# A change to a kernel

A Trainium2 kernel in Tile. Each change is traced through the code before it is run; then its result is given, and at the end why.

## The inputs

From the reference program:

~~~python
D_MODEL = 1024
BATCH = 1
SEQ = 1024
DEPTH = 1
PLE_DIM = 256
W_CONV = D_MODEL
CONV_GROUPS = 8
CONV_K = 31
HG_HEAD_DIM = 128
W_HGRN = D_MODEL
HG_HEADS = W_HGRN // HG_HEAD_DIM
W_MIX = W_CONV + W_HGRN
CHUNK = 64
EPS = 1e-6
W_IN_COLS = 3 * W_CONV + 4 * W_HGRN
_first_inputs = first_inputs
_narrow_inputs = first_inputs
Q_BLOCK = 128
MAX_STREAM_OFFSET = 4096
D_RNN = D_MODEL
LRU_BLOCK_W = 256
LRU_BLOCKS = D_RNN // LRU_BLOCK_W
CONV_W = 4
LRU_C = 8.0
MLA_HEADS = 16
V_HEAD = D_MODEL // MLA_HEADS
QK_NOPE = 64
QK_ROPE = 32
QK_HEAD = QK_NOPE + QK_ROPE
Q_LORA = 768
KV_LORA = 256
ROPE_THETA = 10000.0
N_BRANCH = 2
IN_SPLITS = (D_RNN, D_RNN, Q_LORA, KV_LORA, QK_ROPE, N_BRANCH * D_MODEL)
D_IN = sum(IN_SPLITS)
N_GROUPS = 4
EXPERTS_PER_GROUP = 8
N_EXPERTS = N_GROUPS * EXPERTS_PER_GROUP
TOP_K = 2
D_EXPERT = 256
MOE_BLOCK = 128
_drawn_inputs = setup_inputs
def setup_inputs(seed=0):
    out = dict(first_inputs(seed))
    for name, value in second_inputs(seed + 1).items():
        if name != "x":
            out[name + "_2"] = value
    return out
def setup_inputs(seed=0):
    import zlib
    import numpy as np
    out = dict(_drawn_inputs(seed))
    spreads = {}
    factors = {'norm_mix_g_2': 8.0,
     'w_in_2': 2.791,
     'conv_w_2': 22.648,
     'conv_b_2': 64.0,
     'lru_wa_2': 64.0,
     'lru_ba_2': 64.0,
     'lru_wx_2': 64.0,
     'lru_bx_2': 64.0,
     'lru_lambda_2': 64.0,
     'q_a_g_2': 8.0,
     'w_uq_2': 8.0,
     'kv_a_g_2': 8.0,
     'w_ukv_2': 8.0,
     'q_norm_g_2': 8.0,
     'k_norm_g_2': 8.0,
     'w_out_2': 2.752,
     'norm_ffn_g_2': 8.0,
     'router_group_w_2': 6.4,
     'router_group_b_2': 64.0,
     'router_expert_w_2': 6.262,
     'router_expert_b_2': 55.729,
     'w_gate_2': 5.892,
     'w_up_2': 5.533,
     'w_down_2': 5.532}
    for name, (base, spread) in spreads.items():
        noise = np.random.default_rng([zlib.crc32(name.encode()), seed]).standard_normal(out[name].shape)
        drawn = base * np.exp(spread * noise) if base else spread * noise
        out[name] = __import__('jax').numpy.asarray(drawn.astype(out[name].dtype))
    for name, factor in factors.items():
        out[name] = (out[name] * factor).astype(out[name].dtype)
    return out
~~~

## The kernel

This version passes the check below. Parts that the changes do not touch are left out, as marked.

~~~python
import math
from contextlib import ExitStack
import concourse.bass as bass
import concourse.tile as tile
from concourse import mybir
F32 = mybir.dt.float32
F32R = mybir.dt.float32r
BF = mybir.dt.bfloat16
I32 = mybir.dt.int32
AF = mybir.ActivationFunctionType
OP = mybir.AluOpType
AX = mybir.AxisListType
PSUM = bass.MemoryType.PSUM
DRAM = bass.MemoryType.DRAM
T = 1024
D = 1024
EPS = 1e-6
NT = T // 128
KD = D // 128
TAPS = 31
PAD = TAPS - 1
VECS = [("ln_g", 8), ("conv_w", 8 * TAPS), ("conv_b", 8), ("cn_g", 8), ("cn_b", 8), ("b_pw2", 8), ("lb", 16),
        ("on_g", 8), ("pe_g", 8), ("mix_g", 8), ("cw2", 32), ("cb2", 8), ("ba", 8), ("bx", 8), ("lam", 8),
        ("qa_g", 6), ("kva_g", 2), ("qn_g", 1), ("kn_g", 1), ("ffn_g", 8)]
VOFF = {}
# ... lines 26 to 29 left out
NV = _o
def b32(x):
    return x.bitcast(F32)
class Ctx:
    pass
def setup(tc, ctx, ins):
    nc = tc.nc
    g = Ctx()
    g.tc, g.nc, g.ins = tc, nc, ins
    pool = lambda name, bufs=1, **k: ctx.enter_context(tc.tile_pool(name=name, bufs=bufs, **k))
# ... lines 40 to 42 left out
    g.ps = pool("ps", space=PSUM)
    g.dram = pool("dram", space=DRAM)
    c = g.cst
    g.ident = c.tile([128, 128], F32, name="ident")
    one = c.tile([128, 128], F32, name="one")
# ... lines 48 to 50 left out
    g.one = one
    g.ones1 = one[:, 0:1]
    g.vec = c.tile([128, NV], F32, name="vec")
    nc.sync.dma_start(g.vec, ins["vecs"])
    g.mhalf = c.tile([128, 64], F32, name="mhalf")
    nc.vector.memset(g.mhalf, -0.5)
    return g
def V(g, name, i, n=1):
    return g.vec[:, VOFF[name] + i:VOFF[name] + i + n]
def pm(g):
    return g.ps.tile([128, 512], F32, name="pm", tag="pm", bufs=3)
def pa(g):
    return g.ps.tile([128, 2, 512], F32, name="pa", tag="pa", bufs=2)
def pg(g, *shape):
    return g.ps.tile([128, *shape], F32, name="pg", tag="pg", bufs=1)
def rstd(g, out, ss, inv_n, n):
    nc = g.nc
    t = g.wp.tile([128, 64], F32, name="rst", tag="rst", bufs=4)
    nc.gpsimd.tensor_scalar(t[:, :n], ss, inv_n, EPS, op0=OP.mult, op1=OP.add)
    nc.gpsimd.tensor_tensor(out, t[:, :n], g.mhalf[:, :n], op=OP.pow)
def split_psum(g, h, l, src, scale=None):
    nc = g.nc
    if scale is None:
        nc.scalar.activation(h, src, AF.Copy)
        nc.vector.tensor_tensor(l, src, b32(h), op=OP.subtract)
    else:
        nc.scalar.activation(h, src, AF.Copy, scale=scale)
        nc.vector.scalar_tensor_tensor(l, src, scale, b32(h), op0=OP.mult, op1=OP.subtract)
def piece(g, ap, a, b):
    nc = g.nc
    pool, braw, bufs = g.W
    raw = pool.tile([128, a, b], F32, name="wr", tag="wr", bufs=braw)
    h = pool.tile([128, a, b], F32R, name="wh", tag="wh", bufs=bufs)
    l = pool.tile([128, a, b], F32R, name="wl", tag="wl", bufs=bufs)
    nc.sync.dma_start(raw, ap)
    nc.scalar.activation(h, raw, AF.Copy)
    nc.vector.tensor_tensor(l, raw, b32(h), op=OP.subtract)
    return h, l
def mm3(nc, out, lh, ll, rh, rl, first, last):
    nc.tensor.matmul(out, lh, rh, start=first, stop=False)
    nc.tensor.matmul(out, lh, rl, start=False, stop=False)
    nc.tensor.matmul(out, ll, rh, start=False, stop=last)
def flat(ps):
    return ps.rearrange("p a b -> p (a b)")
def bcol(i):
    return slice((i % 4) * 128, (i % 4) * 128 + 128)
def tcol(i):
    return slice(i * 128, i * 128 + 128)
HALF = (slice(0, 512), slice(512, 1024))
def normed(g, x, sq, ss, n, gain=None):
    nc = g.nc
    nc.scalar.activation(sq, x, AF.Square, accum_out=ss[:, 0:1])
    rstd(g, ss[:, 1:2], ss[:, 0:1], 1.0 / D, 1)
    if gain is None:
        nc.vector.tensor_scalar(n, x, ss[:, 1:2], None, op0=OP.mult)
    else:
        nc.vector.scalar_tensor_tensor(n, x, ss[:, 1:2], gain, op0=OP.mult, op1=OP.mult)
def transposed(g, ns, gname, oh, ol):
    nc = g.nc
    for k in range(KD):
        if k % 2 == 0:
            p2 = pa(g)
        p = p2[:, k % 2]
        for i in range(4):
            nc.tensor.transpose(p[:, tcol(i)], ns[i][:, tcol(k)], g.ident)
        split_psum(g, oh(k), ol(k), p, V(g, gname, k))
def phase_a(g, u, gp):
    nc, tc, ins = g.nc, g.tc, g.ins
    uh, ul = u
    def z(col, evac):
        wh, wl = piece(g, ins["w_in"][col], KD, 128)
        for s in HALF:
            p = pm(g)
            for k in range(KD):
                mm3(nc, p, wh[:, k], wl[:, k], uh[:, k, s], ul[:, k, s], k == 0, k == KD - 1)
            now, behind[:] = list(behind), []
            evac(p, s)
            for f in now:
                f()
    behind = []
    with ExitStack() as ctx:
        pool = lambda name, bufs=1, **k: ctx.enter_context(tc.tile_pool(name=name, bufs=bufs, **k))
        cp = pool("cp")
        hp = lambda name, bufs=1: cp.tile([128, T], F32, name=name, tag="h" + name, bufs=bufs)
        c3 = lambda a: a.rearrange("p (c t) -> p c t", t=128)
        lb0, lb1 = V(g, "lb", 0, 8), V(g, "lb", 8, 8)
        lt = cp.tile([128, 6, 8], F32, name="lt")
        nc.vector.tensor_tensor(lt[:, 0], lb0, lb1, op=OP.max)
        nc.vector.tensor_tensor(lt[:, 1], lb0, lt[:, 0], op=OP.subtract)
        nc.vector.tensor_tensor(lt[:, 2], lb1, lt[:, 0], op=OP.subtract)
        nc.scalar.activation(lt[:, 1:3], lt[:, 1:3], AF.Exp)
        nc.vector.tensor_tensor(lt[:, 3], lt[:, 1], lt[:, 2], op=OP.add)
        nc.vector.reciprocal(lt[:, 3], lt[:, 3])
        nc.vector.tensor_tensor(lt[:, 4], lt[:, 1], lt[:, 3], op=OP.mult)
        nc.vector.tensor_scalar(lt[:, 5], lt[:, 4], -1.0, 1.0, op0=OP.mult, op1=OP.add)
        lb, omlb = lt[:, 4], lt[:, 5]
        masks = {}
        for m in (1, 2, 4, 8, 16, 32, 64):
            mk = cp.tile([128, 64 // m, m], F32, name=f"mk{m}")
# ... lines 150 to 154 left out
        cen = cp.tile([128, 128], F32, name="cen")
        nc.vector.tensor_scalar(cen, g.ident, -1.0 / 128, None, op0=OP.add)
        TAGS = (("qe", 2), ("ke", 2), ("vv", 2), ("at", 1))
        for grp in range(2):
            ns = []
            for i in range(4):
                t = grp * 4 + i
                x = hp(*TAGS[(i // 2) % 2])
                nc.sync.dma_start(x, ins["x"][tcol(t), :])
                sq = hp("kt")
                ss = cp.tile([128, 2], F32, name="ss", tag="nss", bufs=4)
                n = hp(*(("f", 2), ("q", 1), ("vT", 1), ("st", 1))[i])
                normed(g, x, sq, ss, n)
                ns.append(n)
            transposed(g, ns, "ln_g", lambda k: uh[:, k, HALF[grp]], lambda k: ul[:, k, HALF[grp]])
        vs, heads = {}, {}
        def conv_in(i):
            sg = cp.tile([128, T], F32, name="sg", tag="sg", bufs=1)
            z(C_GLU[i], lambda p, s: nc.scalar.activation(sg[:, s], p, AF.Sigmoid))
            v = vs[i] = cp.tile([128, PAD + T], F32, name="v", tag="v", bufs=2)
            nc.gpsimd.memset(v[:, :PAD], 0.0)
            z(C_VAL[i], lambda p, s: nc.vector.tensor_tensor(v[:, PAD + s.start:PAD + s.stop], p, sg[:, s], op=OP.mult))
        def conv(i):
            v = vs.pop(i)
            acc = cp.tile([128, T], F32, name="acc", tag="acc", bufs=1)
            w = V(g, "conv_w", i * TAPS, TAPS)
            nc.vector.tensor_scalar(acc, v[:, PAD:], w[:, PAD:PAD + 1], V(g, "conv_b", i), op0=OP.mult, op1=OP.add)
            for j in range(PAD):
                nc.vector.scalar_tensor_tensor(acc, v[:, j:j + T], w[:, j:j + 1], acc, op0=OP.mult, op1=OP.add)
            pc = pa(g)
            for h in range(2):
                nc.tensor.matmul(pc[:, h, :], cen, acc[:, HALF[h]], start=True, stop=True)
            pc = flat(pc)
            y = cp.tile([128, T], F32, name="y", tag="y", bufs=1)
            nc.scalar.activation(y, pc, AF.Copy)
            sq = cp.tile([128, T], F32, name="sqc", tag="sqc", bufs=1)
            nc.scalar.activation(sq, pc, AF.Square)
            pv = pg(g, 8)
            for t in range(NT):
                nc.tensor.matmul(pv[:, t:t + 1], sq[:, tcol(t)], g.ones1, start=True, stop=True)
            rv = cp.tile([128, 16], F32, name="rv", tag="rv", bufs=2)
            nc.vector.tensor_copy(rv[:, 8:], pv)
            rstd(g, rv[:, :8], rv[:, 8:], 1.0 / 128, 8)
            def out():
                pr = pa(g)
                for t in range(NT):
                    nc.tensor.transpose(pr[:, t // 4, bcol(t)], rv[:, t:t + 1].to_broadcast([128, 128]), g.ident)
                nc.vector.tensor_tensor(y, y, flat(pr), op=OP.mult)
                nc.vector.tensor_scalar(y, y, V(g, "cn_g", i), V(g, "cn_b", i), op0=OP.mult, op1=OP.add)
                sg = cp.tile([128, T], F32, name="sgc", tag="sqc", bufs=1)
                nc.scalar.activation(sg, y, AF.Sigmoid)
                nc.vector.tensor_tensor(y, y, sg, op=OP.mult)
                nc.sync.dma_start(g.cn[i], y)
            behind.append(out)
        def head_in(i):
            f, ke, q, qe = hp("f", 2), hp("ke", 2), hp("q"), hp("qe", 2)
            def ev_f(p, s):
                nc.scalar.activation(f[:, s], p, AF.Sigmoid)
                nc.scalar.activation(ke[:, s], p, AF.Sigmoid, scale=-1.0)
            z(C_F[i], ev_f)
            nc.vector.tensor_scalar(f, f, omlb[:, i:i + 1], lb[:, i:i + 1], op0=OP.mult, op1=OP.add)
            nc.vector.tensor_scalar(ke, ke, omlb[:, i:i + 1], None, op0=OP.mult)
            def ev_q(p, s):
                nc.scalar.activation(q[:, s], p, AF.Sigmoid)
                nc.vector.tensor_tensor(q[:, s], p, q[:, s], op=OP.mult)
            z(C_Q[i], ev_q)
            nc.vector.tensor_tensor(qe, q, f, op=OP.mult)
            nc.vector.tensor_tensor(q, q, ke, op=OP.mult)
            pd = pg(g, 8)
            for c in range(NT):
                nc.tensor.matmul(pd[:, c:c + 1], q[:, tcol(c)], g.ones1, start=True, stop=True)
            dg = cp.tile([128, 8], F32, name="dg", tag="dg", bufs=2)
            nc.vector.tensor_copy(dg, pd)
            vT, v = hp("vT"), hp("vv", 2)
            def ev_i(p, s):
                nc.scalar.activation(vT[:, s], p, AF.Copy)
                def turned():
                    pt = pm(g)
                    for c in range(s.start // 128, s.stop // 128):
                        nc.tensor.transpose(pt[:, bcol(c)], vT[:, tcol(c)], g.ident)
                    nc.scalar.activation(v[:, s], pt, AF.Copy)
                behind.append(turned)
            z(C_I[i], ev_i)
            heads[i] = f, ke, qe, dg, v
        def head(i):
            f, ke, qe, dg, v = heads.pop(i)
            at = hp("at")
            nc.gpsimd.affine_select(c3(at), dg[:, :, None].to_broadcast([128, 8, 128]), pattern=[[0, 8], [-1, 128]],
                                    compare_op=OP.is_equal, fill=0.0, base=0, channel_multiplier=1)
            pr = {1: f}
            for m in (1, 2, 4, 8, 16, 32, 64):
                np_ = 64 // m
                pgm = pg(g, 8, 64)
                qr = c3(qe).rearrange("p c (a two b) -> p c a two b", two=2, b=m)
                for c in range(NT):
                    nc.tensor.matmul(pgm[:, c, :].rearrange("p (a b) -> p a b", b=m), ke[:, tcol(c)],
                                     qr[:, c, :, 1, :], start=True, stop=True)
                ar = c3(at).rearrange("p c (a two b) -> p c a two b", two=2, b=m)
                nc.vector.copy_predicated(ar[:, :, :, 1, :],
                                          masks[m][:, None, :, :].to_broadcast([128, 8, np_, m]).bitcast(I32),
                                          pgm.rearrange("p c (a b) -> p c a b", b=m))
                a = pr[m].rearrange("p (a two) -> p a two", two=2)
                n2 = T // (2 * m)
                qf = qe.rearrange("p (a two b) -> p a two b", two=2, b=m)
                kf = ke.rearrange("p (a two b) -> p a two b", two=2, b=m)
                nc.vector.tensor_tensor(qf[:, :, 1, :], qf[:, :, 1, :], a[:, :, 0, None].to_broadcast([128, n2, m]), op=OP.mult)
                nc.vector.tensor_tensor(kf[:, :, 0, :], kf[:, :, 0, :], a[:, :, 1, None].to_broadcast([128, n2, m]), op=OP.mult)
                nx = cp.tile([128, n2], F32, name=f"pr{m}", tag=f"pr{m}", bufs=1)
# ... lines 263 to 284 left out
            ss = cp.tile([128, 16], F32, name="hss", tag="hss", bufs=2)
            nc.vector.tensor_reduce(ss[:, 8:], c3(sq), axis=AX.X, op=OP.add)
            rstd(g, ss[:, :8], ss[:, 8:], 1.0 / 128, 8)
            o = hp("st")
            nc.vector.tensor_tensor(c3(o), c3(po), ss[:, :8, None].to_broadcast([128, 8, 128]), op=OP.mult)
            gz = hp("gz")
            def ev_g(p, s):
                nc.scalar.activation(gz[:, s], p, AF.Sigmoid)
                nc.vector.tensor_tensor(gz[:, s], p, gz[:, s], op=OP.mult)
            z(C_G[i], ev_g)
            def out():
                pt = pa(g)
                for c in range(NT):
                    nc.tensor.transpose(pt[:, c // 4, bcol(c)], o[:, tcol(c)], g.ident)
                nc.vector.scalar_tensor_tensor(gz, flat(pt), V(g, "on_g", i), gz, op0=OP.mult, op1=OP.mult)
                nc.sync.dma_start(g.yh[i], gz)
            behind.append(out)
        def flush():
            while behind:
                behind.pop(0)()
        head_in(0)
        conv_in(0)
        for i in range(8):
            if i < 7:
                head_in(i + 1)
                conv_in(i + 1)
            else:
                flush()
            head(i)
            conv(i)
        flush()
    for i in range(8):
        def ev(p, s):
            gt = gp.tile([128, 512], F32, name="gt", tag="gt", bufs=2)
            nc.scalar.activation(gt, p, AF.Sigmoid)
            nc.vector.tensor_tensor(gt, p, gt, op=OP.mult)
            nc.sync.dma_start(g.gt[i][:, s], gt)
        z(C_GATE[i], ev)
def load_split(g, pool, src, h, l, tag="xe", bufs=4):
    nc = g.nc
    r = pool.tile([128, T], F32, name="lsr", tag=tag, bufs=bufs)
    nc.sync.dma_start(r, src)
    nc.scalar.activation(h, r, AF.Copy)
    nc.vector.tensor_tensor(l, r, b32(h), op=OP.subtract)
def gemm_tm(g, w, act, kk, evac):
    nc = g.nc
    for nh in range(2):
        pcs = [piece(g, w[nh, q], 2, 512) for q in range(kk // 2)]
        for t in range(NT):
            p = pm(g)
            for k in range(kk):
                h, l = pcs[k // 2]
                mm3(nc, p, *act(k, t), h[:, k % 2], l[:, k % 2], k == 0, k == kk - 1)
            evac(t, nh, p)
def tok(ap, tp, nh):
    return ap[tp * 256:tp * 256 + 256, HALF[nh]].rearrange("(b p) n -> p b n", p=128)
def paired(g, pool, src, fn, after=None):
    cur = {}
    def evac(t, nh, p):
        if t % 2 == 0:
            cur[0] = pool.tile([128, 2, 512], F32, name="xe", tag="xe", bufs=4)
            if src is not None:
                g.nc.sync.dma_start(cur[0], tok(src, t // 2, nh))
        fn(cur[0][:, t % 2], t, nh, p)
        if after is not None and t % 2:
            after(cur[0], t // 2, nh)
    return evac
def nt_tile(ntp):
    return [ntp.tile([128, KD, 512], F32R, name=f"nt{s}", tag=f"nt{s}", bufs=2) for s in "hl"]
def phase_a2(g, ap, tp):
    nc, ins = g.nc, g.ins
    parts = []
    for i in range(8):
        h = ap.tile([128, T], F32R, name="ah", tag="ah", bufs=8)
        l = ap.tile([128, T], F32R, name="al", tag="al", bufs=8)
        load_split(g, tp, g.yh[i], h, l)
        parts.append((h, l))
    gemm_tm(g, ins["w_out_b"], lambda k, t: [x[:, tcol(t)] for x in parts[k]], KD,
            paired(g, tp, ins["x"], lambda x, t, nh, p: nc.vector.tensor_tensor(x, p, x, op=OP.add),
                   lambda x, tp_, nh: nc.sync.dma_start(tok(g.hp, tp_, nh), x)))
def conv_parts(g, chp, tp):
    parts = []
    for i in range(8):
        h = chp.tile([128, T], F32R, name="ch", tag="ch", bufs=8)
        l = chp.tile([128, T], F32R, name="cl", tag="cl", bufs=8)
        load_split(g, tp, g.cn[i], h, l)
        parts.append((h, l))
    return parts
def phase_pw2(g, parts, yc, tp):
    nc, ins = g.nc, g.ins
    for c in range(8):
        if c % 4 == 0:
            pcs = [piece(g, ins["w_pw2"][c // 4, q], 2, 512) for q in range(4)]
        gt = tp.tile([128, T], F32, name="gt", tag="xe", bufs=4)
# ... lines 379 to 390 left out
def phase_b(g, yc, ntp):
    nc, tc, ins = g.nc, g.tc, g.ins
    with ExitStack() as ctx:
        pool = lambda name, bufs=1, **k: ctx.enter_context(tc.tile_pool(name=name, bufs=bufs, **k))
        bp = pool("b")
        h = bp.tile([128, NT, D], F32, name="h")
        fg = bp.tile([128, D], F32, name="fg")
# ... lines 398 to 402 left out
        for k in range(2):
            ph = bp.tile([128, T], F32R, name=f"ph{k}")
            pl = bp.tile([128, T], F32R, name=f"pl{k}")
            load_split(g, bp, ins["pT"][k], ph, pl)
            pt.append((ph, pl))
        def norm(grp, gname):
            ns = []
            for i in range(4):
                sq = bp.tile([128, D], F32, name="sq", tag="sq", bufs=1)
                ss = bp.tile([128, 2], F32, name="ss", tag="nss", bufs=8)
                n = bp.tile([128, D], F32, name="n", tag="xe", bufs=4)
                normed(g, h[:, grp * 4 + i], sq, ss, n)
                ns.append(n)
            u = nt_tile(ntp)
            transposed(g, ns, gname, lambda k: u[0][:, k], lambda k: u[1][:, k])
            return u
# ... lines 419 to 423 left out
        def add_gate(x, t, nh, p):
            gt = bp.tile([128, 512], F32, name="gt", tag="gt", bufs=2)
            nc.scalar.activation(gt, p, AF.Sigmoid)
            nc.vector.tensor_tensor(gt, x, gt, op=OP.mult)
            nc.vector.tensor_tensor(h[:, t, HALF[nh]], h[:, t, HALF[nh]], gt, op=OP.add)
        gemm_tm(g, ins["w_pg"], sel(nt), KD, paired(g, bp, g.pe, add_gate))
        un = []
        for grp in range(2):
            for i in range(4):
                t = grp * 4 + i
                sq = bp.tile([128, D], F32, name="sq", tag="sq", bufs=1)
                ss = bp.tile([128, 2], F32, name="ss", tag="nss", bufs=8)
# ... lines 436 to 439 left out
def projector(g, un):
    nc = g.nc
    def proj(col, evac, m=128):
        wh, wl = piece(g, g.ins["w_in2"][col], KD, 128)
        for half in range(2):
            ah, al = un[half]
            p = pm(g)
            for k in range(KD):
                mm3(nc, p[:m], wh[:, k, :m], wl[:, k, :m], ah[:, k], al[:, k], k == 0, k == KD - 1)
            evac(p, HALF[half])
    return proj
def phase_c1(g, proj):
    nc, tc, ins = g.nc, g.tc, g.ins
    with ExitStack() as ctx:
        cp = ctx.enter_context(tc.tile_pool(name="c1", bufs=1))
        sp = cp.tile([128, 8, 8], F32, name="sp")
# ... lines 456 to 473 left out
        w4 = lambda name, bufs=2, dt=F32: cp.tile([128, T], dt, name=name, tag=name, bufs=bufs)
        def conv_in(blk):
            r = []
            for j in range(2):
                i = blk * 2 + j
                xp = cp.tile([128, 3 + T], F32, name="xp", tag="xp", bufs=2)
                nc.gpsimd.memset(xp[:, :3], 0.0)
                proj(C2_X[i], lambda p, s: nc.scalar.activation(xp[:, 3 + s.start:3 + s.stop], p, AF.Copy))
                a = w4("xa", 3)
                w = V(g, "cw2", i * 4, 4)
                nc.vector.tensor_scalar(a, xp[:, 3:], w[:, 3:4], V(g, "cb2", i), op0=OP.mult, op1=OP.add)
                for t in range(3):
                    nc.vector.scalar_tensor_tensor(a, xp[:, t:t + T], w[:, t:t + 1], a, op0=OP.mult, op1=OP.add)
                h, l = w4("xh", dt=F32R), w4("xl", dt=F32R)
                nc.scalar.activation(h, a, AF.Copy)
                nc.vector.tensor_tensor(l, a, b32(h), op=OP.subtract)
                r.append((a, h, l))
            return r
        def gates(blk, xs):
            ws = [piece(g, ins[n][blk], 2, 256) for n in ("wa", "wx")]
            rs, gi = [], []
# ... lines 495 to 531 left out
        xs = conv_in(0)
# ... lines 533 to 537 left out
def phase_c2(g, proj, qc, kvc, small):
    nc, tc = g.nc, g.tc
    with ExitStack() as ctx:
        cp = ctx.enter_context(tc.tile_pool(name="c2", bufs=1))
        rope_tables(g, cp, small)
        kp = cp.tile([128, T], F32, name="kp")
# ... lines 544 to 547 left out
        kt = cp.tile([128, 3, 8, 32], F32, name="kt")
# ... lines 549 to 552 left out
        st = small["st"]
        for nm, cs in (("kv", (6, 7)), ("q", range(6))):
            pv = pg(g, 6, 8)
            for c in cs:
                o, k, gn = (qc, c, V(g, "qa_g", c)) if c < 6 else (kvc, c - 6, V(g, "kva_g", c - 6))
                sq = cp.tile([128, T], F32, name="sq", tag="sq", bufs=2)
                def ev(p, s):
                    nc.scalar.activation(sq[:, s], p, AF.Square)
                    split_psum(g, o[0][:, k, s], o[1][:, k, s], p, gn)
# ... lines 562 to 571 left out
def rope(g, pool, out, x, tab, shape, eng=None):
    nc = g.nc
    eng = eng or nc.vector
    x1, x2 = x[..., 0:16], x[..., 16:32]
    c1, s2, s1, c2 = tab
    ta = pool.tile(shape, F32, name="ra", tag="ra", bufs=1)
    tb = pool.tile(shape, F32, name="rb", tag="rb", bufs=1)
    eng.tensor_tensor(ta, x1, c1, op=OP.mult)
    eng.tensor_tensor(tb, x2, s2, op=OP.mult)
    eng.tensor_tensor(tb, ta, tb, op=OP.subtract)
    eng.tensor_tensor(ta, x1, s1, op=OP.mult)
# ... lines 583 to 585 left out
FREQ = [float.fromhex(x) for x in (
# ... lines 587 to 591 left out
def rope_tables(g, pool, small):
    nc, ins = g.nc, g.ins
    assert abs(sum(PI2) - 2 * math.pi) < 1e-13
    pi = pool.tile([128, 8], I32, name="posi")
    nc.sync.dma_start(pi, ins["pos"])
    pf = pool.tile([128, 8], F32, name="posf")
    nc.vector.tensor_copy(pf, pi)
    ang = pool.tile([128, 8, 16], F32, name="ang")
    for i in range(16):
        nc.vector.tensor_scalar(ang[:, :, i], pf, FREQ[i], None, op0=OP.mult)
    n = pool.tile([128, 8, 16], F32, name="angn")
# ... lines 603 to 612 left out
    for nm, src in (("tq", "qn_row"), ("tk", "kn_row")):
        gr = pool.tile([128, 32], F32, name="gr" + nm)
        nc.sync.dma_start(gr, ins[src][None, :].to_broadcast([128, 32]))
        tab = []
        for j, (a, o) in enumerate(((n, 0), (ang, 16), (ang, 0), (n, 16))):
            t = small["pool"].tile([128, 8, 16], F32, name=f"{nm}{j}")
# ... lines 619 to 621 left out
def phase_d1(g, qc, kvc, small, other):
    nc, tc, ins = g.nc, g.tc, g.ins
    with ExitStack() as ctx:
        dp = ctx.enter_context(tc.tile_pool(name="d1", bufs=1))
        for hg in range(4):
            wk = piece(g, ins["w_ukv"][hg], 2, 512)
            wq = [piece(g, ins["w_uq"][hg, q], 2, 384) for q in range(3)]
            for tg in range(4):
                T2 = slice(tg * 2, tg * 2 + 2)
                qs = dp.tile([128, 2, 4, 96], F32, name="qs", tag="qs", bufs=2)
                kv = dp.tile([128, 2, 4, 64], F32, name="kv", tag="kv", bufs=2)
                vv = dp.tile([128, 2, 2, 128], F32, name="vv", tag="vv", bufs=2)
# ... lines 634 to 649 left out
                sq = dp.tile([128, 2, 4, 96], F32, name="sq", tag="sq", bufs=2)
                ss = dp.tile([128, 2, 2, 4], F32, name="ss", tag="ss", bufs=3)
                rr = dp.tile([128, 2, 2, 4], F32, name="rr", tag="rr", bufs=3)
                nc.scalar.activation(sq, qs, AF.Square)
                nc.vector.tensor_reduce(ss[:, 0], sq, axis=AX.X, op=OP.add)
                sk = dp.tile([128, 2, 4, 64], F32, name="sk", tag="sq", bufs=2)
# ... lines 656 to 665 left out
                kn = dp.tile([128, 2, 4, 96], F32, name="kn", tag="kn", bufs=2)
# ... lines 667 to 678 left out
MASK = -2.0 ** 100
def phase_d2(g, ld, qp, later, small, r, rt):
    nc, tc, ins = g.nc, g.tc, g.ins
    scale = 96 ** -0.5
    t4 = lambda pool, name, bufs=1, dt=F32: pool.tile([128, T], dt, name=name, tag=name, bufs=bufs)
    tiles, mt, todo = {}, {}, []
    zero = qp.tile([128, 64], F32, name="zero")
    nc.gpsimd.memset(zero, 0.0)
    qpat, kpat = (qp.tile([128, 8, 2], F32, name=n) for n in ("qpat", "kpat"))
    aux = g.wp.tile([128, 8, 2], F32, name="aux", tag="rst", bufs=4)
    def where(out, block, row, base, op=OP.is_equal):
        nc.gpsimd.affine_select(out, out, pattern=[[block, 8], [0, 2]], compare_op=op, fill=0.0, base=base,
                                channel_multiplier=row)
# ... lines 692 to 707 left out
    qk, mxt, vv = [], [], []
    def head_tiles(i):
        qk.append([t4(qp, f"{n}{i}", 1, F32R) for n in ("qTh", "qTl", "kTh", "kTl")])
        nc.gpsimd.tensor_copy(further(qk[i][0], 114), spread(qpat, 114))
        nc.gpsimd.tensor_copy(further(qk[i][2], 114), spread(kpat, 114))
        mxt.append(qp.tile([128, 112], F32, name=f"mxt{i}"))
        nc.gpsimd.memset(mxt[i][:, :96], 0.0)
        nc.gpsimd.memset(mxt[i][:, 96:104], 1.0)
    def load(hp):
        tm = tiles[hp] = {}
        for nm, src, w in (("q", g.qd, 192), ("k", g.kd, 192), ("v", g.vd, 128)):
            tm[nm] = ld.tile([128, 8, w], F32, name="l" + nm, tag="l" + nm, bufs=1)
            nc.sync.dma_start(tm[nm], src[hp])
    def split_v(hp):
        h, l = (x.rearrange("p b (c d) -> p b c d", d=64)[:, :, 0:3:2] for x in vv[hp % 2])
        src = tiles[hp]["v"].rearrange("p b (c d) -> p b c d", d=64)
        nc.scalar.activation(h, src, AF.Copy)
        nc.vector.tensor_tensor(l, src, b32(h), op=OP.subtract)
    def prep(n, nm, half):
        s = HALF[half]
        h, l = qk[n % 2][:2] if nm == "q" else qk[n % 2][2:]
        src = tiles[n // 2][nm]
        p = pm(g)
        for t in range(s.start // 128, s.stop // 128):
            nc.tensor.transpose(p[:96, bcol(t)], src[:, t, n % 2 * 96:n % 2 * 96 + 96], g.ident)
        split_psum(g, h[:96, s], l[:96, s], p[:96], small[nm + "g"][:96])
    def largest(n, qb):
        qh, _, kh, _ = qk[n % 2]
        nk = (qb + 1) * 128
        ps = flat(pa(g)) if nk > 512 else pm(g)
        for c in range(0, nk, 512):
            w = max(256, min(512, nk - c))
            nc.tensor.matmul(ps[:, c:c + w], qh[:104, tcol(qb)], kh[:104, c:c + w], start=True, stop=True)
        nc.vector.tensor_reduce(mxt[n % 2][:, 104 + qb:105 + qb], ps[:, :nk], axis=AX.X, op=OP.max)
    def shift(n):
        p = pm(g)
        nc.tensor.transpose(p[:112, :128], mxt[n % 2], g.ident)
        m = p[96:112, :128].rearrange("p (h t) -> p h t", h=2)
        nc.vector.tensor_tensor(further(qk[n % 2][0], 112), m[:, None].to_broadcast([16, 8, 2, 64]), spread(qpat, 112), op=OP.mult)
    STEPS = [(c, kb) for c in range(2) for kb in range(0, 4 * c + 4, 2)]
    NS = len(STEPS)
    off = lambda c, kb: max(0, kb - 4 * c) * 128
    def scores(i):
# ... lines 751 to 753 left out
        ps = pa(g)
        P = dp.tile([128, 2, 512], F32, name="P", tag="P", bufs=2)
        h = dp.tile([128, 2, 512], F32R, name="pth", tag="pth", bufs=3)
        l = dp.tile([128, 2, 512], F32R, name="ptl", tag="ptl", bufs=3)
# ... lines 758 to 778 left out
        hp, hh = n // 2, n % 2
# ... lines 780 to 797 left out
    def gates(hp):
        gm[hp] = [op_.tile([128, T], F32, name=n, tag="wr", bufs=2) for n in ("g1", "m0")]
        nc.sync.dma_start(gm[hp][0], g.g1[hp])
        nc.sync.dma_start(gm[hp][1], g.m0[hp])
    def split(hp, yb):
        if hp < 6:
            while todo:
                add_out(*todo.pop(0))
            h, l = t4(op_, "mth", 2, F32R), t4(op_, "mtl", 2, F32R)
        else:
            h, l = (dp.tile([128, T], F32R, name="mt", tag="pt" + n, bufs=3) for n in "hl")
        mt[hp] = h, l
        nc.scalar.activation(h, yb, AF.Copy)
        nc.vector.tensor_tensor(l, yb, b32(h), op=OP.subtract)
    def finish(hp):
# ... lines 813 to 816 left out
        eng = nc.vector if hp == 7 else nc.gpsimd
# ... lines 818 to 820 left out
        rs = dp.tile([128, 8, 2], F32, name="rs", tag="rs", bufs=2)
        for h in range(2):
            nc.vector.reciprocal(rs[:, :, h], p[:, :, 1 - h])
        for half, s in enumerate(HALF):
            re = dp.tile([128, 4, 2, 64], F32, name="re", tag="re")
# ... lines 826 to 834 left out
        eng.tensor_tensor(yb, yb, g1, op=OP.mult)
        eng.tensor_tensor(yb, yb, m0, op=OP.add)
# ... lines 837 to 842 left out
        todo.extend((hp, pcs, t, nh) for t in range(NT) for nh in range(2))
    def add_out(hp, pcs, t, nh):
        p = pm(g)
        for k in range(2):
            a = mt[hp - 1 + k]
            mm3(nc, p, a[0][:, tcol(t)], a[1][:, tcol(t)], pcs[nh][0][:, k], pcs[nh][1][:, k], k == 0, k == 1)
        x = acc[:, t, HALF[nh]]
        nc.vector.tensor_tensor(x, p, x, op=OP.add)
# ... lines 851 to 864 left out
    op_, dp, acc = later()
    g.W = op_, 2, 2
    pts = {0: scores(0)}
    for i in range(2):
        vv.append([dp.tile([128, 8, 192], F32R, name=f"v{n}{i}", tag=f"v{n}{i}") for n in "hl"])
# ... lines 870 to 879 left out
    for i in range(total + 1):
# ... lines 881 to 902 left out
        if i == total - 5:
            for nh in range(2):
                raw = op_.tile([128, 2, 512], F32, name="wr", tag="wr", bufs=2)
                nc.sync.dma_start(raw, ins["w_out2"][nh, 3])
                h, l = (qp.tile([128, 2, 512], F32R, name="w" + x, tag="qk"[nh] + "T" + x + "0") for x in "hl")
# ... lines 908 to 932 left out
NE = 32
NB = 48
BIG = float(1 << 20)
def router_consts(g, rp):
    nc = g.nc
    r = {}
    def iota(name, pat, base=0, cm=0):
        t = rp.tile([128] + [n for _, n in pat], F32, name=name)
        nc.gpsimd.iota(t, pattern=pat, base=base, channel_multiplier=cm, allow_small_or_imprecise_dtypes=True)
        r[name] = t
# ... lines 943 to 948 left out
    for n in ("tri", "onb"):
        r[n] = rp.tile([128, 128], BF, name=n)
    nc.vector.memset(r["onb"], 1.0)
    nc.vector.tensor_scalar(r["tri"], r["row"], r["part"], None, op0=OP.is_gt)
    r["b"] = rp.tile([128, 36], F32, name="rbias")
    nc.sync.dma_start(r["b"], g.ins["b_rt"][None, :].to_broadcast([128, 36]))
    r["lg"] = rp.tile([128, 8, 36], F32, name="lg")
    r["m"] = rp.tile([128, 3, 8], F32, name="rmx")
    r["oe"] = rp.tile([128, 8, 2, 32], F32, name="oe")
    r["ob"] = rp.tile([128, 8, 32], BF, name="ob")
    r["cnt"] = rp.tile([128, 32], F32, name="cnt")
    r["rkk"] = rp.tile([128, 2, 8], F32, name="rkk")
    return r
def route_group(g, rp, r, t0):
# ... lines 963 to 965 left out
    work = rp.tile([128, 536], F32, name="rg", tag="rt")
    used = [0]
    def til(*s):
        a, n = used[0], 4 * math.prod(s)
        used[0] += n
        x = work[:, a:a + n]
        return x.rearrange("p (t a b) -> p t a b", t=4, a=s[0]) if len(s) == 2 else x.rearrange("p (t a) -> p t a", t=4)
# ... lines 973 to 979 left out
    def first(x, n, mx, one):
        rev = bcast(r[f"rev{n}"][:, None, :], n)
        v.tensor_reduce(mx, x, axis=AX.X, op=OP.max)
        v.tensor_tensor(j[:, :, :n], x, bcast(mx[:, :, None], n), op=OP.is_equal)
        v.tensor_tensor(j[:, :, :n], j[:, :, :n], rev, op=OP.mult)
        v.tensor_reduce(top, j[:, :, :n], axis=AX.X, op=OP.max)
        v.tensor_tensor(one, rev, bcast(top[:, :, None], n), op=OP.is_equal)
# ... lines 987 to 1015 left out
def route_slots(g, r, rt):
    nc = g.nc
    pt = pm(g)
    for t in range(NT):
        for k in range(2):
            nc.tensor.matmul(pt[:, :96], r["pl"][:, t, k], r["bk"][:, t, :, k], start=t == 0 and k == 0,
                             stop=t == NT - 1 and k == 1)
    slot_tokens(g, r, pt, rt["tok"][:, :32], 32)
    pc = pm(g)
    for s in range(NT):
        nc.tensor.matmul(pc[:, :32], r["onb"], r["ob"][:, s], start=s == 0, stop=s == NT - 1)
    nc.vector.tensor_copy(r["cnt"], pc[:, :32])
def slot_tokens(g, r, pt, out, n):
    nc = g.nc
    td = r["td"] = r["pool"].tile([128, 3, 32], F32, name="td", tag="td", bufs=2)
    td = td[:, :, :n]
    nc.vector.tensor_copy(td, pt[:, :3 * n].rearrange("p (a b) -> p a b", a=3))
    nc.vector.scalar_tensor_tensor(out, td[:, 0], 128.0, td[:, 1], op0=OP.mult, op1=OP.add)
def router_in(g, ld, qp, acc, r):
    nc, ins = g.nc, g.ins
    fg = ld.tile([128, D], F32, name="fg", tag="lv", bufs=1)
    nc.sync.dma_start(fg, ins["ffn_row"][None, :].to_broadcast([128, D]))
    a, b = (ld.tile([128, 1536], F32, name="e" + x, tag="l" + x, bufs=1) for x in "kq")
    r["pl"] = a[:, :1024].bitcast(BF).rearrange("p (t k n) -> p t k n", t=8, k=2)
    wr = a[:, 1024:1312].rearrange("p (k e) -> p k e", e=36)
# ... lines 1041 to 1044 left out
    def tile_(t):
        ss = qp.tile([128, 2], F32, name="ss", tag="nss", bufs=4)
        n = qp.tile([128, D], F32, name="n", tag=f"qT{'hl'[t % 2]}1")
        normed(g, acc[:, t], n, ss, n, fg)
        nc.sync.dma_start(g.xn[tcol(t), :], n)
        nT = qp.tile([128, KD, 128], F32, name="nT", tag=f"kT{'hl'[t % 2]}1")
# ... lines 1051 to 1061 left out
def route_rest(g, r, rt):
    nc, rp = g.nc, r["pool"]
    v = nc.vector
    til = lambda name, *s: rp.tile([128, *s], F32, name=name, tag=name.rstrip("01"))
# ... lines 1066 to 1085 left out
    on = til("on32", 32)
# ... lines 1087 to 1103 left out
    for k in range(2):
# ... lines 1105 to 1128 left out
        v.tensor_tensor(rt["slot"][:, k], sl, lo[:, 0], op=OP.mult)
        v.scalar_tensor_tensor(rt["slot"][:, 2 + k], sl, -33.0 * 128, lo[:, 1], op0=OP.add, op1=OP.mult)
# ... lines 1131 to 1133 left out
        bk = rp.tile([128, 8, 3, 16], BF, name=f"bko{k}", tag="bko")
        v.tensor_scalar(bk[:, :, 1], ohb, r["part"], None, op0=OP.mult)
        v.tensor_copy(bk[:, :, 2], ohb)
        plo = rp.tile([128, 8, 128], BF, name=f"plo{k}", tag="plo")
# ... lines 1138 to 1144 left out
def weight_split(g, wp, raw, wraw, eng=None):
    nc = g.nc
    gh = wp.tile([128, 8, 512], F32R, name="gh", tag="gh", bufs=2)
    dh = wp.tile([128, 2, D], F32R, name="dh", tag="dh", bufs=2)
    ls = []
    for i, (w, h) in enumerate((("gate", gh[..., :256]), ("up", gh[..., 256:]), ("down", dh))):
        rw = raw.tile([128, 2048], F32, name="mw", tag="mw", bufs=3)
        wraw(w, rw)
        split = lambda x: x.rearrange("p (a b) -> p a b", a=8 if i < 2 else 2)
        l = split(raw.tile([128, 2048], F32R, name="ml", tag="ml", bufs=5))
        nc.scalar.activation(h, split(rw), AF.Copy)
        (eng or nc.vector).tensor_tensor(l, split(rw), b32(h), op=OP.subtract)
        ls.append(l)
    return gh, ls[:2], dh, ls[2]
def moe_in(g, mp, xsrc):
    nc = g.nc
    x = mp.tile([128, D], F32, name="mx", tag="mx", bufs=3)
    xsrc(x)
    p = pa(g)
    for j in range(8):
        nc.tensor.transpose(p[:, j // 4, bcol(j)], x.rearrange("p (d j) -> p j d", j=8)[:, j, :], g.ident)
    xh = mp.tile([128, 8, 128], F32R, name="xh", tag="mxh", bufs=2)
    xl = mp.tile([128, 8, 128], F32R, name="xl", tag="mxl", bufs=2)
    split_psum(g, flat(xh), flat(xl), flat(p))
    return xh, xl
def moe_up(g, mp, xs, ws):
# ... lines 1171 to 1179 left out
    hb = mp.tile([128, 256], F32, name="hb", tag="hb", bufs=3)
# ... lines 1181 to 1183 left out
def moe_down(g, mp, hb, ws, ydst):
# ... lines 1185 to 1189 left out
    hh = mp.tile([128, 2, 128], F32R, name="hh", tag="hh", bufs=2)
    hl = mp.tile([128, 2, 128], F32R, name="hl", tag="hl", bufs=2)
    split_psum(g, hh, hl, pt)
    y = mp.tile([128, D], F32, name="my", tag="my", bufs=2)
# ... lines 1194 to 1199 left out
def combine(g, wp, rt, off, res, src, k0, dst):
    nc = g.nc
    for tp in range(NT // 2):
        y = wp.tile([128, 4, D], F32, name="fy", tag="gh", bufs=2)
# ... lines 1204 to 1212 left out
def phase_m(g, acc, r, rt, out, mp, wp, raw):
    nc, tc, ins = g.nc, g.tc, g.ins
# ... lines 1215 to 1218 left out
    def gather(idx):
        return lambda x: nc.gpsimd.indirect_dma_start(out=x, out_offset=None, in_=g.xn, in_offset=off(idx))
    def gathered(idx):
        return lambda w, rw: nc.gpsimd.indirect_dma_start(out=rw, out_offset=None, in_=wv[w], in_offset=off(idx))
    def prep(e):
        src = gathered(rt["wi"][:, 0:1]) if e == NE else lambda w, rw: nc.sync.dma_start(rw, wv[w][tcol(e), :])
        xs = moe_in(g, mp, gather(rt["tok"][:, e:e + 1]))
        return weight_split(g, wp, raw, src, nc.gpsimd if e < 1 else None), xs
    ws, xs = prep(0)
# ... lines 1228 to 1238 left out
    with tc.If(n > 0):
        cur, tmp, dst = rt["cur"], rt["tmp"], rt["dst"]
        zero = mp.tile([128, D], F32, name="zero", tag="my", bufs=2)
# ... lines 1242 to 1260 left out
def cols_in2():
    order = []
    for blk in range(4):
        i = 2 * blk
        order += [i * 128, i * 128 + 128]
        for j in (i, i + 1):
            order += [1024 + j * 128, 3104 + j * 128, 4128 + j * 128]
    return order + [2048 + j * 128 for j in range(8)]
def tile_kernel(tc, out, stages=None, **ins):
    nc = tc.nc
    with ExitStack() as ctx:
        g = setup(tc, ctx, ins)
        c = g.cst
        dr = lambda name, shape: g.dram.tile(shape, F32, name=name)
        g.cn, g.yh, g.gt = dr("cn", [8, 128, T]), dr("yh", [8, 128, T]), dr("gt", [8, 128, T])
        g.hp, g.x2, g.xn, g.pe = (dr(n, [T, D]) for n in ("hp", "x2", "xn", "pe"))
# ... lines 1277 to 1281 left out
        def opened(stack, name, side, **k):
            return stack.enter_context(tc.tile_pool(name=name, bufs=1, side=side, **k))
# ... lines 1284 to 1289 left out
        u = [up.tile([128, KD, T], F32R, name=f"u{s}") for s in "hl"]
# ... lines 1291 to 1293 left out
        small = {"st": c.tile([128, 2, 8], F32, name="st"), "eq": c.tile([128, 8], F32, name="eqv"),
                 "rkv": c.tile([128, 8], F32, name="rkv"), "kss": c.tile([128, 8], F32, name="kss"),
                 "kr": c.tile([128, 8, 32], F32, name="kr")}
        for nm in "qk":
            t = c.tile([128, 1], F32, name=nm + "g")
# ... lines 1299 to 1301 left out
        rt = {"c": c.tile([128, 4, 8], F32, name="rtc"), "slot": c.tile([128, 4, 8], I32, name="rts"),
              "tok": c.tile([128, NB], I32, name="rtt"), "wi": c.tile([128, 16], I32, name="rtw"),
              "more": c.tile([1, 1], I32, name="rtm"), "cur": c.tile([128, 2, 16], I32, name="cur"),
              "tmp": c.tile([128, 2, 16], I32, name="curt"), "dst": c.tile([128, 1], I32, name="dst")}
# ... lines 1306 to 1324 left out
        qc = [lp.tile([128, 6, T], F32R, name=f"qc{s}") for s in "hl"]
        kvc = [lp.tile([128, 2, T], F32R, name=f"kvc{s}") for s in "hl"]
# ... lines 1327 to 1333 left out
        def later():
            lat.close()
            right.close()
            acc.append(opened(ctx, "acc", "right").tile([128, NT, D], F32, name="acc"))
            return opened(d2s, "w2", "left"), opened(d2s, "d2", "left"), acc[0]
        acc = []
        q0 = opened(d2s, "q0", "left")
        tq = q0.tile([128, 4, 8, 16], F32, name="tq", tag="rt")
# ... lines 1342 to 1349 left out
        raw = opened(ctx, "raw", "right")
        r["pool"] = opened(ctx, "r2", "left")
        mp = opened(ctx, "m", "left")
        nc.gpsimd.memset(mp.tile([128, 64], F32, name="edge"), 0.0)
        phase_m(g, acc[0], r, rt, out, mp, opened(ctx, "mg", "left"), raw)
C_GLU = [6 * i for i in range(8)]
C_VAL = [6 * i + 1 for i in range(8)]
C_F = [6 * i + 2 for i in range(8)]
C_Q = [6 * i + 3 for i in range(8)]
C_I = [6 * i + 4 for i in range(8)]
C_G = [6 * i + 5 for i in range(8)]
C_GATE = [48 + i for i in range(8)]
def cols_in():
    order = []
    for i in range(8):
        order += [8 + i, i, 32 + i, 24 + i, 40 + i, 48 + i]
    return order + [16 + i for i in range(8)]
def blocks(w, cols):
    import numpy as np
    k, n = w.shape
    return np.ascontiguousarray(w.reshape(k // 128, 128, n // cols, cols).transpose(2, 1, 0, 3))
def pack(inputs):
    import numpy as np
    a = {n: np.asarray(v) for n, v in inputs.items()}
    def col(v):
        v = v.reshape(-1)
        return v.reshape(-1, 128).T
    def pad(v):
        o = np.zeros((128, 1), v.dtype)
        o[:v.size, 0] = v.reshape(-1)
        return o
# ... lines 1381 to 1395 left out
    def pieces(w):
        k, n = w.shape
        return w.reshape(k // 256, 2, 128, n // 512, 512).transpose(3, 0, 2, 1, 4)
# ... lines 1399 to 1417 left out
    wr = np.concatenate([a["router_group_w_2"][0], a["router_expert_w_2"][0]], axis=1)
# ... lines 1419 to 1423 left out
def kernel(**inputs):
# ... lines 1425 to 1429 left out
    for name, a in pack(inputs).items():
        arrays["in_" + name] = a
        args[name] = nc.dram_tensor("in_" + name, a.shape, mybir.dt.from_np(a.dtype), kind="ExternalInput").ap()
    out = nc.dram_tensor("out_0_dram", (T, D), F32, kind="ExternalOutput").ap()
# ... lines 1434 to 1438 left out
~~~

## The check

Each version is built for the chip and then run in the instruction-level simulator with its race detector on. The run must end, and the outputs must be finite and agree with the reference within bounds. A version can fail by a data race, a semaphore race, a deadlock, NaN or inf, wrong values, a read of memory that it has not written, or a refusal by the build. The simulator fills memory that was never written with NaN and refuses most reads of bytes that still belong to an earlier tile. Tile gives a tile its slot at its first write; tiles of one tag take their slots in the order in which the code first writes them, while other ready work may be reordered; a deadlock over slots is found when the kernel is built.

## Change 1, to the kernel above

~~~diff
--- before.py
+++ after.py
@@ -51,7 +51,6 @@
     g.one = one
     g.ones1 = one[:, 0:1]
     g.vec = c.tile([128, NV], F32, name="vec")
-    nc.sync.dma_start(g.vec, ins["vecs"])
     g.mhalf = c.tile([128, 64], F32, name="mhalf")
     nc.vector.memset(g.mhalf, -0.5)
     return g
@@ -76,7 +75,7 @@
     else:
         nc.scalar.activation(h, src, AF.Copy, scale=scale)
         nc.vector.scalar_tensor_tensor(l, src, scale, b32(h), op0=OP.mult, op1=OP.subtract)
-def piece(g, ap, a, b):
+def piece(g, ap, a, b, eng=None):
     nc = g.nc
     pool, braw, bufs = g.W
     raw = pool.tile([128, a, b], F32, name="wr", tag="wr", bufs=braw)
@@ -84,7 +83,7 @@
     l = pool.tile([128, a, b], F32R, name="wl", tag="wl", bufs=bufs)
     nc.sync.dma_start(raw, ap)
     nc.scalar.activation(h, raw, AF.Copy)
-    nc.vector.tensor_tensor(l, raw, b32(h), op=OP.subtract)
+    (eng or nc.vector).tensor_tensor(l, raw, b32(h), op=OP.subtract)
     return h, l
 def mm3(nc, out, lh, ll, rh, rl, first, last):
     nc.tensor.matmul(out, lh, rh, start=first, stop=False)
@@ -118,21 +117,43 @@
     nc, tc, ins = g.nc, g.tc, g.ins
     uh, ul = u
     def z(col, evac):
-        wh, wl = piece(g, ins["w_in"][col], KD, 128)
+        w = piece(g, ins["w_in"][col], KD, 128)
         for s in HALF:
-            p = pm(g)
-            for k in range(KD):
-                mm3(nc, p, wh[:, k], wl[:, k], uh[:, k, s], ul[:, k, s], k == 0, k == KD - 1)
-            now, behind[:] = list(behind), []
-            evac(p, s)
-            for f in now:
-                f()
+            zh(w, evac, s)
+    def zh(w, evac, s):
+        wh, wl = w
+        p = pm(g)
+        for k in range(KD):
+            mm3(nc, p, wh[:, k], wl[:, k], uh[:, k, s], ul[:, k, s], k == 0, k == KD - 1)
+        now, behind[:] = list(behind), []
+        evac(p, s)
+        for f in now:
+            f()
     behind = []
     with ExitStack() as ctx:
         pool = lambda name, bufs=1, **k: ctx.enter_context(tc.tile_pool(name=name, bufs=bufs, **k))
         cp = pool("cp")
         hp = lambda name, bufs=1: cp.tile([128, T], F32, name=name, tag="h" + name, bufs=bufs)
         c3 = lambda a: a.rearrange("p (c t) -> p c t", t=128)
+        TAGS = (("qe", 2), ("ke", 2), ("vv", 2), ("at", 1))
+        def x_in(grp):
+            xs = []
+            for i in range(4):
+                xs.append(hp(*TAGS[(i // 2) % 2]))
+                nc.sync.dma_start(xs[i], ins["x"][tcol(grp * 4 + i), :])
+            return xs
+        def tokens(grp, xs):
+            ns = []
+            for i, x in enumerate(xs):
+                sq = hp("kt")
+                ss = cp.tile([128, 2], F32, name="ss", tag="nss", bufs=4)
+                n = hp(*(("f", 2), ("q", 1), ("vT", 1), ("st", 1))[i])
+                normed(g, x, sq, ss, n)
+                ns.append(n)
+            transposed(g, ns, "ln_g", lambda k: uh[:, k, HALF[grp]], lambda k: ul[:, k, HALF[grp]])
+        x0 = x_in(0)
+        nc.sync.dma_start(g.vec, ins["vecs"])
+        tokens(0, x0)
         lb0, lb1 = V(g, "lb", 0, 8), V(g, "lb", 8, 8)
         lt = cp.tile([128, 6, 8], F32, name="lt")
         nc.vector.tensor_tensor(lt[:, 0], lb0, lb1, op=OP.max)
@@ -154,19 +175,6 @@
             masks[m] = mk
         cen = cp.tile([128, 128], F32, name="cen")
         nc.vector.tensor_scalar(cen, g.ident, -1.0 / 128, None, op0=OP.add)
-        TAGS = (("qe", 2), ("ke", 2), ("vv", 2), ("at", 1))
-        for grp in range(2):
-            ns = []
-            for i in range(4):
-                t = grp * 4 + i
-                x = hp(*TAGS[(i // 2) % 2])
-                nc.sync.dma_start(x, ins["x"][tcol(t), :])
-                sq = hp("kt")
-                ss = cp.tile([128, 2], F32, name="ss", tag="nss", bufs=4)
-                n = hp(*(("f", 2), ("q", 1), ("vT", 1), ("st", 1))[i])
-                normed(g, x, sq, ss, n)
-                ns.append(n)
-            transposed(g, ns, "ln_g", lambda k: uh[:, k, HALF[grp]], lambda k: ul[:, k, HALF[grp]])
         vs, heads = {}, {}
         def conv_in(i):
             sg = cp.tile([128, T], F32, name="sg", tag="sg", bufs=1)
@@ -206,26 +214,26 @@
                 nc.vector.tensor_tensor(y, y, sg, op=OP.mult)
                 nc.sync.dma_start(g.cn[i], y)
             behind.append(out)
-        def head_in(i):
+        def head_in(i, between=None):
             f, ke, q, qe = hp("f", 2), hp("ke", 2), hp("q"), hp("qe", 2)
+            vT, v = hp("vT"), hp("vv", 2)
+            dg = cp.tile([128, 8], F32, name="dg", tag="dg", bufs=2)
             def ev_f(p, s):
                 nc.scalar.activation(f[:, s], p, AF.Sigmoid)
                 nc.scalar.activation(ke[:, s], p, AF.Sigmoid, scale=-1.0)
-            z(C_F[i], ev_f)
-            nc.vector.tensor_scalar(f, f, omlb[:, i:i + 1], lb[:, i:i + 1], op0=OP.mult, op1=OP.add)
-            nc.vector.tensor_scalar(ke, ke, omlb[:, i:i + 1], None, op0=OP.mult)
+            def then_f():
+                nc.vector.tensor_scalar(f, f, omlb[:, i:i + 1], lb[:, i:i + 1], op0=OP.mult, op1=OP.add)
+                nc.vector.tensor_scalar(ke, ke, omlb[:, i:i + 1], None, op0=OP.mult)
             def ev_q(p, s):
                 nc.scalar.activation(q[:, s], p, AF.Sigmoid)
                 nc.vector.tensor_tensor(q[:, s], p, q[:, s], op=OP.mult)
-            z(C_Q[i], ev_q)
-            nc.vector.tensor_tensor(qe, q, f, op=OP.mult)
-            nc.vector.tensor_tensor(q, q, ke, op=OP.mult)
-            pd = pg(g, 8)
-            for c in range(NT):
-                nc.tensor.matmul(pd[:, c:c + 1], q[:, tcol(c)], g.ones1, start=True, stop=True)
-            dg = cp.tile([128, 8], F32, name="dg", tag="dg", bufs=2)
-            nc.vector.tensor_copy(dg, pd)
-            vT, v = hp("vT"), hp("vv", 2)
+            def then_q():
+                nc.vector.tensor_tensor(qe, q, f, op=OP.mult)
+                nc.vector.tensor_tensor(q, q, ke, op=OP.mult)
+                pd = pg(g, 8)
+                for c in range(NT):
+                    nc.tensor.matmul(pd[:, c:c + 1], q[:, tcol(c)], g.ones1, start=True, stop=True)
+                nc.vector.tensor_copy(dg, pd)
             def ev_i(p, s):
                 nc.scalar.activation(vT[:, s], p, AF.Copy)
                 def turned():
@@ -234,7 +242,19 @@
                         nc.tensor.transpose(pt[:, bcol(c)], vT[:, tcol(c)], g.ident)
                     nc.scalar.activation(v[:, s], pt, AF.Copy)
                 behind.append(turned)
-            z(C_I[i], ev_i)
+            steps = (C_F[i], ev_f, then_f), (C_Q[i], ev_q, then_q), (C_I[i], ev_i, lambda: None)
+            if between is None:
+                for col, ev, then in steps:
+                    z(col, ev)
+                    then()
+            else:
+                ws = [piece(g, ins["w_in"][col], KD, 128, nc.gpsimd) for col, ev, then in steps]
+                for w, (col, ev, then) in zip(ws, steps):
+                    zh(w, ev, HALF[0])
+                between()
+                for w, (col, ev, then) in zip(ws, steps):
+                    zh(w, ev, HALF[1])
+                    then()
             heads[i] = f, ke, qe, dg, v
         def head(i):
             f, ke, qe, dg, v = heads.pop(i)
@@ -302,7 +322,8 @@
         def flush():
             while behind:
                 behind.pop(0)()
-        head_in(0)
+        x1 = x_in(1)
+        head_in(0, lambda: tokens(1, x1))
         conv_in(0)
         for i in range(8):
             if i < 7:
~~~

### Trace

1. The diff, hunk by hunk.
 - `setup`: the DMA into `g.vec` leaves; it returns in `phase_a` between `x_in(0)` and `tokens(0, x0)`.
 - `piece`: an `eng` argument for the subtraction that writes `wl`.
 - `z` is split into `z` and `zh`, one half of 512 columns each; PSUM tag `pm`, list `behind`.
 - `x_in` and `tokens` replace the group loop; tags `hqe`, `hke`, `hkt`, `nss`, `hf`, `hq`, `hvT`, `hst`, and `uh`/`ul`.
 - The old loop over both groups leaves; group 0 now runs before `lt`, group 1 later.
 - `head_in`: `vT`, `v`, `dg` are named earlier; `then_f`, `then_q` become functions; with `between` three pieces are made, three first halves run, then `between()`, then three second halves.
 - The main sequence: `x1 = x_in(1)` and `head_in(0, lambda: tokens(1, x1))`.

2. `g.vec`. The first printed read in `phase_a` is `split_psum(g, oh(k), ol(k), p, V(g, gname, k))` in `tokens(0, x0)`, after `nc.sync.dma_start(g.vec, ins["vecs"])`; the `lb0`, `lb1` reads follow as well. Is there any reader between `setup` and `phase_a`? `tile_kernel` is partly left out around `nm + "g"`, so that cannot be settled here. Every printed reader comes after the write.

3. `piece` with `nc.gpsimd`. The operands are `raw` (SBUF), `b32(h)` (SBUF) and `l` (SBUF). The Trainium skill's PSUM page bars GpSimd from PSUM only, and nothing here is in PSUM. The engine can do a two-input `tensor_tensor`; it is slower but legal.

4. `zh`. For one call: `pm(g)`, 8 trips of `mm3`, k = 0 with start, k = 7 with stop, then `evac`, then the deferred functions. `z` calls it for (0, 512) and (512, 1024), as before. The group `start` at k = 0 and `stop` at k = 7 is intact. The order of `behind` is unchanged for `between is None`.

5. `x_in(0)` and `tokens(0, x0)`. The `x` tiles take `hqe` twice (i = 0, 1) and `hke` twice (i = 2, 3), each tag with 2 buffers. The `n` tiles take `hf` (2), `hq` (1), `hvT` (1), `hst` (1). All four `n` are read by `transposed`, which writes `uh[:, k, 0:512]`; after that those slots are free. Nothing blocks: no earlier tile holds those tags, and each `sq` in `hkt` is dropped within its own trip.

6. `x_in(1)`. The DMAs give `x1[0]`, `x1[1]` both slots of `hqe` and `x1[2]`, `x1[3]` both slots of `hke` once group 0's `x` are read. They stay held until `normed` in `tokens(1, x1)` reads them.

7. `head_in(0, between)`, first halves. The first writes of the tiles in code order:
 - `zh` of C_F, half 0: `nc.scalar.activation(f[:, s], ...)` gives `f` one slot of `hf`; `ke[:, s]` asks for a slot of `hke`.
 - `zh` of C_Q, half 0: `nc.scalar.activation(q[:, s], p, AF.Sigmoid)` gives `q` the single slot of `hq`.
 - `zh` of C_I, half 0: `nc.scalar.activation(vT[:, s], p, AF.Copy)` gives `vT` the single slot of `hvT`.
 `qe` is first written in `then_q`, thus later; `v` is first written in `turned`.

8. Now `between()`, that is `tokens(1, x1)`. Its tiles, in code order: i = 0 takes `hf` (2 buffers, the other one free after group 0); i = 1 takes `hq`, 1 buffer; i = 2 takes `hvT`, 1 buffer; i = 3 takes `hst`, 1 buffer. Question: can `n` of i = 1 get the slot of `hq`? The order within a tag is the order of first writes in the code, so `q` of head 0 comes before this `n`. The slot is released only after the last access of `q`.

9. The last accesses of `q`: `ev_q` on HALF[1], then `nc.vector.tensor_tensor(q, q, ke, op=OP.mult)` and the 8 matmuls of `then_q` with `q[:, tcol(c)]`. All stand after `between()`. `ev_q` on HALF[1] needs the `pm` result of `mm3(nc, p, wh[:, k], wl[:, k], uh[:, k, s], ul[:, k, s], ...)` with s = (512, 1024).

10. Who writes `uh[:, k, 512:1024]`? Only `tokens(1, x1)`, through `transposed(..., lambda k: uh[:, k, HALF[grp]], ...)` with grp = 1. For each k it transposes `ns[i][:, tcol(k)]` for i = 0..3, which includes `n` of i = 1, the tile that is waiting for `hq`. So: `n`(1) waits for the release of `q`; `q` is released after `then_q`; `then_q` waits for C_Q half 1; C_Q half 1 reads `uh` half 1; `uh` half 1 needs `n`(1). That is a closed cycle.

11. Could reordering break it? If `n`(1) were written first, `q` could wait behind it and all would go on, but tiles of one tag are written in code order, and `q`'s first write stands before `between()`. Other ready work moving about does not alter the order inside `hq`. Could `hq` have a second slot? `hp("q")` takes the default `bufs=1`, and the `n` list says `("q", 1)`; there is one slot.

12. The same test on `hvT`. `vT` is first written in C_I half 0; its second half is written from C_I half 1 and read by the second `turned`. `n`(2) takes `("vT", 1)` and waits for it. C_I half 1 also reads `uh` half 1, so this tag closes a second cycle of the same kind.

13. The same test on `hke`. `ke` asks for a slot in C_F half 0 while `x1[2]` and `x1[3]` hold both. Their release needs `normed` for i = 2, 3, and i = 2 writes `n`(2) into `hvT`, which stands behind `vT`. The square and the statistics of `x1[3]` need no `hvT`, and `n`(3) uses `hst`, so `x1[3]` could free a slot if `hkt` allows it. This one is at most an extra strand of the knot already found.

14. The old code had no such cycle: both groups ran through `transposed` before `head_in(0)` wrote `q` or `vT`, so every `n` in `hq` and `hvT` was done before `q` and `vT` came up.

15. Three pieces held at once ask for three `wh` and `wl` buffers. The `g.W` of this phase is set in left-out lines of `tile_kernel`, so nothing is concluded from it. SBUF totals cannot be formed, and no tag gains a buffer in the printed lines.

16. Weighing. The operands are legal and the printed reads of `g.vec` follow its load. The cycle over the one slot of `hq`, repeated over `hvT`, does not depend on timing: it follows from code order and one buffer. A deadlock over slots is found at build, before any value or race could be checked. The forecast is that the build will stop with a deadlock.

Verdict before the run: it deadlocks (chance of passing: 3 in 100).

### Result

The version deadlocked.

~~~text
DeadlockException: Deadlock detected!
Tile v_1539 (needed by I-1540, InstMemset from kernel.py::183) is waiting for a slot of tag 'v' (without tag= or offset=, a tile's tag is its name) of pool 'cp' (bufs=2); all of that tag's slots are held by v_588, v_918.
Tile q_349 (needed by I-354, InstTensorScalarPtr from kernel.py::104) is waiting for a slot of tag 'hq' of pool 'cp' (bufs=1); all of that tag's slots are held by q_236.
Tile wr_789 (needed by I-792, InstDMACopy from kernel.py::84) is waiting for a slot of tag 'wr' (without tag= or offset=, a tile's tag is its name) of pool 'w1' (bufs=2); all of that tag's slots are held by wr_655, wr_717.
Tile wh_656 (needed by I-659, InstActivation from kernel.py::85) is waiting for a slot of tag 'wh' (without tag= or offset=, a tile's tag is its name) of pool 'w1' (bufs=5); all of that tag's slots are held by wh_242, wh_248, wh_254, wh_525, wh_591.
Tile vT_357 (needed by I-362, InstTensorScalarPtr from kernel.py::104) is waiting for a slot of tag 'hvT' of pool 'cp' (bufs=1); all of that tag's slots are held by vT_238.
Tile pa_397 (needed by I-398, InstMatmult from kernel.py::114) is waiting for a slot of tag 'pa' (without tag= or offset=, a tile's tag is its name) of pool 'ps' (bufs=2); all of that tag's slots are held by pa_371, pa_384.
If the tiles on a line above must be live at the same time, raise bufs= for their tag or give some of them another tag.
  line 1455, in kernel: with tile.TileContext(nc) as tc:
~~~

## Trying a fix

Steps 10 and 12 found this: q_349 and vT_357, group 1's `n` for i = 1 and 2, wait on head 0's q_236 and vT_238. A repair needs tags that no unfinished tile of head 0 holds; `hat` and `hvv` already exist and are idle there.

~~~diff
--- before.py
+++ after.py
@@ -148,5 +148,5 @@
                 sq = hp("kt")
                 ss = cp.tile([128, 2], F32, name="ss", tag="nss", bufs=4)
-                n = hp(*(("f", 2), ("q", 1), ("vT", 1), ("st", 1))[i])
+                n = hp(*(("f", 2), ("at", 1), ("vv", 2), ("st", 1))[i])
                 normed(g, x, sq, ss, n)
                 ns.append(n)
~~~

`at` is first written in `head(0)` and `v` in `turned`, both after `between()`, so all four normalized tiles can finish and free `x1` for `ke`. Both tags keep their size and count, so no space is added. The message shows no wait on `hke`, and five `wh` slots hold the three pieces. What remains is a left-out early reader of `g.vec` that the deadlock hid, a small risk. Chance of passing: 88 in 100.

The patched version passed the check.

The run confirms that the build finds an order and that the values hold in the simulator; the patched version was not run on a chip. The patch cures the fault and keeps every part of the change. Group 0 moves to `hat` and `hvv` too, which the cycle did not require. In `hat` group 1's `n` still waits for group 0's, as it would have in `hq`. The forecast feared an early reader of `g.vec` in left-out lines; the check failed on none.

## Why change 1 failed

The deciding rule, given with the check, is that tiles of one tag are first written in code order, so in a tag of one buffer a later tile waits for the last use of the earlier one. Before the change both groups had passed through `transposed` before `head_in(0)` wrote `q` or `vT`; that order protected these lines. The waits on `pa`, `wr`, `wh` and `v` are likely knock-on.

On a chip. The build stops while the instructions are being ordered, so no program exists and nothing reaches a chip.

The trace in hindsight. Step 10 decided it, after steps 7 to 9, and step 12's `hvT` cycle holds as well.

Step 11 overstates: with `n`(1) first, "`q` could wait behind it and all would go on". By step 12 the `hvT` cycle would still close, because `n`(2) would stay behind `vT`.

Step 13 left `hke` open as "at most an extra strand"; the message lists no wait on `hke`. The printed order agrees: `x1[3]` writes its `n` into the free `hst`, so it can give up its slot. The patched version leaves `x1[2]` and `x1[3]` in `hke` and passes.

Step 15 rested on left-out lines. The message gives `wh` 5 buffers, enough for the three pieces.

To carry over. When work that fills one half of an input is moved between the two halves of its consumers, list every tag it takes and check that no such tag already has all its slots held by tiles whose last use needs that half.
